# A change to a kernel

A Trainium2 kernel in Tile. Each change is traced through the code before it is run; then its result is given, and at the end why.

## The inputs

From the reference program:

~~~python
D_MODEL = 2048
BATCH = 1
SEQ = 256
DEPTH = 1
HEAD_DIM = 64
N_FOX_HEADS = 16
N_DIL_HEADS = 16
FOX_WIDTH = N_FOX_HEADS * HEAD_DIM
DIL_WIDTH = N_DIL_HEADS * HEAD_DIM
MIX_WIDTH = FOX_WIDTH + DIL_WIDTH
ROPE_THETA = 500000.0
ROPE_DIM = HEAD_DIM // 4
DILATED_PAIRS = ((128, 1), (512, 4), (2048, 16))
Q_BLOCK = 128
PEER_HEADS = 8
PEER_N_KEYS = 128
PEER_N_EXPERTS = PEER_N_KEYS * PEER_N_KEYS
PEER_KEY_DIM = 256
PEER_HALF = PEER_KEY_DIM // 2
PEER_TOPK = 16
PEER_TOKEN_BLOCK = 128
RMS_EPS = 1e-6
IN_COLS = 3 * FOX_WIDTH + N_FOX_HEADS + 3 * DIL_WIDTH
PLE_DIM = 256
D_CONV = D_MODEL // 2
CONV_K = 3
D_REC = D_MODEL // 2
HG_HEAD_DIM = 128
HG_HEADS = D_REC // HG_HEAD_DIM
HG_VDIM = D_REC // HG_HEADS
CHUNK = 64
EPS = 1e-6
LB_FLOOR = 1e-30
IN_SPLITS = [D_CONV, D_CONV, D_CONV, D_CONV,
             D_REC, D_REC, D_REC, D_REC,
             D_MODEL, D_MODEL]
IN_COLS_2 = sum(IN_SPLITS)
_drawn_inputs = setup_inputs
def setup_inputs(seed=0):
    out = dict(first_inputs(seed))
    for name, value in second_inputs(seed + 1).items():
        if name != "x":
            out[name + "_2"] = value
    return out
def setup_inputs(seed=0):
    import zlib
    import numpy as np
    out = dict(_drawn_inputs(seed))
    spreads = {}
    factors = {'fox_out_gain': 4.857,
     'dil_out_gain': 4.738,
     'ffn_norm_gain': 8.0,
     'final_norm_gain': 2.694,
     'norm_mix_g_2': 4.107,
     'hg_norm_g_2': 64.0,
     'ple_norm_g_2': 64.0,
     'final_norm_g_2': 7.724,
     'p_2': 8.0,
     'w_ple_gate_2': 8.0,
     'w_ple_proj_2': 8.0}
    for name, (base, spread) in spreads.items():
        noise = np.random.default_rng([zlib.crc32(name.encode()), seed]).standard_normal(out[name].shape)
        drawn = base * np.exp(spread * noise) if base else spread * noise
        out[name] = __import__('jax').numpy.asarray(drawn.astype(out[name].dtype))
    for name, factor in factors.items():
        out[name] = (out[name] * factor).astype(out[name].dtype)
    return out
~~~

## The kernel

This version passes the check below. Parts that the changes do not touch are left out, as marked.

~~~python
from collections import deque
from contextlib import ExitStack
import concourse.act_sets as act_sets
import concourse.bass as bass
import concourse.tile as tile
from concourse import mybir
from concourse._compat import with_exitstack
F32 = mybir.dt.float32
F32R = mybir.dt.float32r
BF16 = mybir.dt.bfloat16
I32 = mybir.dt.int32
U8 = mybir.dt.uint8
# ... lines 13 to 36 left out
class Stream:
    def __init__(self, k, units):
        self.k, self.units = k, units
        self.raw, self.w, self.done, self.i = {}, {}, 0, 0
    def _half(self, parts=1):
# ... lines 42 to 47 left out
        if i == 0:
            self.raw = k.p_raw.tile([128, 2080], F32, name="raw", tag="raw")
            for j in range(parts):
                s = slice(j * n // parts, (j + 1) * n // parts)
# ... lines 52 to 58 left out
        for s in (slice(0, m // 2), slice(m // 2, m)) if parts > 1 else (slice(0, m),):
            nc.scalar.copy(hi[:, s], r[:, s])
            nc.vector.tensor_sub(lo[:, s], r[:, s], hi[:, s].bitcast(F32))
        self.w.setdefault(u, []).append((hi, lo))
    def next(self):
        self.i += 1
        while self.done < min(2 * self.i + HL - 2, 2 * len(self.units)):
# ... lines 66 to 73 left out
def fm(k, acc, w, act, k0=0, nk=16, part=None):
    ah, al = act
    part = part or (0, nk)
    for j in range(*part):
        hi, lo = w[(j + k0) // 8]
        f = slice((j + k0) % 8 * 128, ((j + k0) % 8 + 1) * 128)
# ... lines 80 to 85 left out
def tm(k, accs, halves, act, kb, first, last, nk=2, n=512, off=0, pitch=None, final=True, toks=(0, 1)):
    ah, al = act
    pitch = pitch or n
    for i, (hi, lo) in enumerate(halves):
        for j in range(nk):
            m = slice(off + j * pitch, off + j * pitch + n)
            kk = kb + i * nk + j
            st, sp = first and i + j == 0, last and i == len(halves) - 1 and j == nk - 1
            for t in toks:
                ts = slice(t * 128, (t + 1) * 128)
# ... lines 96 to 100 left out
def rsqrt(k, out, x, eng=None):
# ... lines 102 to 108 left out
    for _ in range(3):
# ... lines 110 to 124 left out
def after(k, n, f):
    k.due.setdefault(k.tick + n, []).append(f)
def pump(k, n=1):
    for _ in range(n):
# ... lines 129 to 131 left out
        if k.bg:
            k.bg.popleft()()
def pump_by(k, us):
# ... lines 135 to 137 left out
    while k.bg and k.credit > 0:
# ... lines 139 to 143 left out
def drain(k):
    while k.bg or k.due:
# ... lines 146 to 196 left out
def attention(k, bias, qT, kT, v, mask, on_pair):
    nc = k.nc
    E, ET, OTp = {}, {}, {}
    def s1(h):
# ... lines 201 to 213 left out
        for t in range(2):
            s = slice(0, 128) if t == 0 else slice(128, 384)
            nc.vector.tensor_tensor_reduce(lg[:, s], ps[:, s], mask[:, s], 1.0, BIG, op0=OP.add,
                                           op1=OP.min, accum_out=st[:, t:t + 1])
        for t in range(2):
            s = slice(0, 128) if t == 0 else slice(128, 384)
# ... lines 220 to 222 left out
        for t in range(2):
            s = slice(0, 128) if t == 0 else slice(128, 384)
# ... lines 225 to 253 left out
def phase_attn(k, A):
    nc, st = k.nc, k.stream
    with ExitStack() as ctx:
# ... lines 257 to 291 left out
        for c in range(2):
# ... lines 293 to 316 left out
            fv_acc.append(accs)
# ... lines 318 to 430 left out
        for half in range(2):
# ... lines 432 to 437 left out
            for c in range(4):
# ... lines 439 to 445 left out
                if half:
                    sumsq_chunk(k, k.ss, c)
                    k.bg.append(lambda c=c: chunk_T(k, c, k.gn[:, G_FFN:G_FFN + 16]))
# ... lines 449 to 457 left out
def units_peer(A, k):
# ... lines 459 to 461 left out
    u += [(lambda raw, n=n, r=r: k.gather(raw, n, r), 2048) for n, (_, r) in enumerate(lists())]
    return u
def phase_peer(k, A):
# ... lines 465 to 469 left out
    with ExitStack() as ctx:
        pp = ctx.enter_context(k.tc.tile_pool(name="pp", bufs=1))
        early = ctx.enter_context(ExitStack())
        pw = early.enter_context(k.tc.tile_pool(name="pw", bufs=2))
# ... lines 474 to 536 left out
        slot, F, state = {}, [], {}
# ... lines 538 to 547 left out
        def to_slots():
# ... lines 549 to 560 left out
            for t in range(2):
                F.append(pp.tile([128, 128], F32, name="F%d" % t))
# ... lines 563 to 565 left out
        def ones_at(q):
            ts = slice(4 * q, 4 * q + 4)
            a = pw.tile([128, 4, 128], F32R, name="oa", tag="oa", bufs=3)
            e = pw.tile([128, 4, 128], F32, name="oe", tag="oe")
# ... lines 570 to 573 left out
        def gates_at(q):
            ts = slice(4 * q, 4 * q + 4)
# ... lines 576 to 581 left out
        def place(q):
# ... lines 583 to 585 left out
            ps = [bank(k, "bg") for _ in range(2)]
# ... lines 587 to 590 left out
            for j in range(2):
# ... lines 592 to 595 left out
                hot[q].append((o, v[:, 1]))
# ... lines 597 to 610 left out
        def used(g, x):
# ... lines 612 to 616 left out
            if g % 8 == 7:
                state["placed%d" % (g // 8)] = True
# ... lines 619 to 683 left out
        def lists_hot(q):
            cs = slice(4 * q, 4 * q + 4)
            a = (pp.tile([128, 4, 128], F32R, name="oa", tag="sl_g") if q % 4 == 3 else
                 pw.tile([128, 4, 128], F32R, name="oa", tag="oa", bufs=3))
            e = pw.tile([128, 4, KT], F32, name="oe", tag="oe")
# ... lines 689 to 694 left out
        def lists_keys(q):
            if q % 3 == 2:
                b = [pw.tile([128, 2, 2, KT], F32R, name="ob", tag="oh") for _ in range(2)]
# ... lines 698 to 732 left out
        Gs, late = [{}, {}], [deque(), deque()]
        def load_g(m, t, tag, bufs=1):
            gt = pp.tile([128, 8, 128], F32, name="gt", tag=tag, bufs=bufs)
            nc.gpsimd.dma_start(gt, g_d[8 * t:8 * t + 8, :, m * 128:(m + 1) * 128].rearrange("g p x -> p g x"))
            return gt.rearrange("p g (i t) -> p i g t", t=16)
        def times(gh, gt, j):
            x = gh.rearrange("p a (g t) -> p a g t", t=16)
            nc.gpsimd.tensor_mul(x, x, gt[:, (j % 2) * 4:(j % 2) * 4 + 4])
        def store(j, gh, ts):
            nc.gpsimd.dma_start(hm_d[1 + 512 * j:1 + 512 * (j + 1), ts].rearrange("(a p) t -> p a t", p=128), gh)
        lates = [0]
        def load_late(j, t):
            if j // 2 not in Gs[t]:
                Gs[t].clear()
                Gs[t][j // 2] = load_g(j // 2, t, "gst%d" % (j // 2 % 2) if t else "gtd", 1 if t else 2)
            x = pp.tile([128, 4, 128], F32, name="ght", tag="ght%d" % (lates[0] % 3))
            lates[0] += 1
            nc.gpsimd.dma_start(x, gh_d[j].rearrange("p (a t) -> p a t", t=256)[:, :, t * 128:(t + 1) * 128])
            return x, Gs[t][j // 2]
# ... lines 752 to 754 left out
        scaled = []
        pair = []
        for g in range(16):
            if g < 15:
                w = st.next()
                acc = bank(k, "acc")[:, :256]
            if g == 14:
                pair = [(acc, w), (bank(k, "acc")[:, :256], st.peek())]
                for q in range(4):
                    for o, x in pair:
                        fm(k, o, x, k.act, part=(4 * q, 4 * q + 4))
                    if q == 1:
                        st.used()
                        st.used()
                    qs = slice(4 * q, 4 * q + 4)
                    split(k, k.act[0][:, qs, :], k.act[1][:, qs, :], scaled.pop(0))
            elif g == 15:
                acc = pair[1][0]
            elif g == 0:
                fm(k, acc, w, k.act, part=(0, 12))
                drain(k)
                fm(k, acc, w, k.act, part=(12, 16))
                z0 = pw.tile([1, 256], F32, name="z0", tag="qT")
                nc.gpsimd.memset(z0, 0.0)
                nc.gpsimd.dma_start(hm_d[0:1, :], z0)
            else:
                fm(k, acc, w, k.act)
            if g == 1:
                ms = k.p_sm.tile([128, 2], F32, name="ms", tag="ms")
                mean_eps(k, ms, k.ss, D)
                rsqrt(k, r, ms)
            if g == 4:
                row_bc(k, Rb, r)
            qT = pw.tile([128, 256], F32, name="qT", tag="qT")
            nc.scalar.copy(qT, acc)
            if g < 2:
                pump(k)
            elif g < 14:
                pump_by(k, 3.2)
            else:
                pump(k)
            if 6 <= g <= 12 and g % 2 == 0:
                q = g // 2 - 3
                x = pw.tile([128, 4, 256], F32, name="xr", tag="ob" if q == 3 else "ghs", bufs=2 if q == 3 else 3)
                a, b = [o[:, 4 * q:4 * q + 4, :].bitcast(F32) for o in k.act]
                nc.gpsimd.tensor_add(x, a, b)
                nc.gpsimd.tensor_mul(x, x, Rb[:, None, :].to_broadcast([128, 4, 256]))
                scaled.append(x)
            k.bg.appendleft(step(0.0, lambda g=g, qT=qT: scores(g, qT)))
            if g % 2:
                k.bg.extend(topk_steps(g // 2))
        def prepare():
            def lag():
                return step(DV, lambda: None)
            yield step(0.7, last[0])
            for _ in range(3):
                yield step(0.3, lambda: None)
            yield step(2.0, gates)
            yield lag()
            yield step(0.6, to_slots)
            yield lag()
            yield step(1.4, lambda: ones_at(0))
            yield step(1.4, lambda: (ones_at(1), gates_at(0)))
            for q in range(65):
                yield step(2.9, lambda q=q: place_steps(q))
            yield lag()
            yield step(2.0, lists_flags)
            yield lag()
            yield step(0.2, lists_count)
            yield lag()
            yield step(0.2, lists_sum)
            yield lag()
            yield step(2.5, lists_over)
            yield step(3.0, lists_place)
            yield step(1.6, lists_split)
            yield step(1.7, lambda: lists_hot(0))
            yield step(1.7, lambda: (lists_hot(1), lists_keys(0)))
            for q in range(33):
                yield step(1.7, lambda q=q: lists_steps(q))
            yield lag()
# ... lines 835 to 840 stand in the diff
                return
            if "placed1" not in state:
                nc.scalar.dma_start(gh_d[j], gh.rearrange("p a t -> p (a t)"))
# ... lines 844 to 849 stand in the diff
                times(gh[:, :, t * 128:(t + 1) * 128], state["gt"][t], j)
            n = ORDER.index(j) + 1
            if n < 32 and ORDER[n] // 2 != j // 2:
                state["g"], state["gt"] = ORDER[n] // 2, [load_g(ORDER[n] // 2, t, "gtd", 2) for t in range(2)]
            if j == JS:
                hst = state["hst"] = pp.tile([128, 2, 4, 256], F32R, name="hst", tag="gst%d" % (JS // 2 % 2))
                after(k, 3, lambda: split(k, hst[:, 0], hst[:, 1], gh))
            else:
                store(j, gh, slice(0, 256))
        def catch_up(i):
            n = 0
            if "placed1" in state:
# ... lines 862 to 871 stand in the diff
                    j = late[t].popleft()
                    pend.append((j, t, load_late(j, t)))
        prev = None
        for i in range(NE):
            j, a = ORDER[i // 4], i % 4
            w = st.next()
            acc = bank(k, "acc")[:, :256]
            fm(k, acc, w, k.act)
            if a == 0:
                gh = pw.tile([128, 4, 256], F32, name="ghs", tag="ghs", bufs=3)
            if i:
                hidden(*prev)
            prev = (j, a, gh, acc)
            if i == NE - 1:
                hidden(*prev)
            pump_by(k, DV)
            catch_up(i)
            if i == NE - 5:
                drain(k)
        assert not k.bg and not late[0] and not late[1] and not pend
        early.close()
        pw = ctx.enter_context(k.tc.tile_pool(name="pu", bufs=2))
        ss = k.p_sm.tile([128, 2, 4], F32, name="ss", tag="ss")
        ss2 = k.p_sm.tile([128, 2, 4], F32, name="ss2", tag="ss2")
        k.ss, k.ss2 = ss, ss2
        def add(c):
            for t in range(2):
                hv = k.h[:, t, c * 512:(c + 1) * 512]
                nc.vector.tensor_add(hv, hv, accs[c][t])
        raws = {}
        def get(out, table, idx, n):
            nc.gpsimd.indirect_dma_start(out=out, out_offset=None, in_=table,
                                         in_offset=bass.IndirectOffsetOnAxis(ap=idx, axis=0),
                                         bounds_check=n - 1, oob_is_err=False)
        def gather(raw, n, r):
            get(raw, up, L["idx"][:, 0, r:r + 1], NE * 128)
            raws[n] = pw.tile([128, 256], F32, name="hr", tag="hr", bufs=4)
            get(raws[n], hm_d, L["idx"][:, 1, r:r + 1], JS * 512 + 1)
        k.gather = gather
        def overflow_tile(d, ex):
            ps = bank(k, "bg")
            for c in range(NE):
                a = pw.tile([128, 128], F32, name="xa", tag="xa")
                nc.vector.tensor_scalar(a, iota, d[:, c:c + 1], None, op0=OP.is_equal)
                nc.tensor.matmul(ps[:, :1], a, ex[:, c:c + 1], start=c == 0, stop=c == NE - 1)
            v = pp.tile([128, 1], F32, name="xv")
            nc.vector.tensor_copy(v, ps[:, :1])
            idx = indices(v, 1, "x")
            x = pw.tile([128, 2048], F32, name="xu", tag="xu", bufs=1)
            get(x, up, idx[:, 0, :], NE * 128)
            y = pw.tile([128, 256], F32, name="xh", tag="hr", bufs=4)
            get(y, hm_d, idx[:, 1, :], JS * 512 + 1)
            h = pw.tile([128, 2, 256], F32R, name="xs", tag="hh", bufs=3)
            split(k, h[:, 0], h[:, 1], y)
            for c in range(4):
                cs = slice(c * 512, (c + 1) * 512)
                w = pw.tile([128, 2, 512], F32R, name="xw", tag="xw", bufs=1)
                split(k, w[:, 0], w[:, 1], x[:, cs])
                for t in range(2):
                    ts = slice(t * 128, (t + 1) * 128)
                    o = bank(k, "bg")
                    for i, (p, q) in enumerate(((0, 0), (0, 1), (1, 0))):
                        nc.tensor.matmul(o, h[:, p, ts], w[:, q], start=i == 0, stop=i == 2)
                    nc.vector.tensor_add(k.h[:, t, cs], k.h[:, t, cs], o)
            nc.vector.tensor_scalar(d, d, -128.0, None, op0=OP.add)
        def overflow():
            d = L["d"]
            turns = nc.values_load(L["nx"][0:1, 1:2], min_val=0, max_val=NE)
            with k.tc.If(turns > 0):
                nc.vector.tensor_scalar(d, d, -128.0 * KT, None, op0=OP.add)
                ex = pw.tile([128, 128], F32, name="xe", tag="xe", bufs=1)
                nc.vector.tensor_scalar(ex, iota, 128.0, pi, op0=OP.mult, op1=OP.add)
                with k.tc.For_i(0, turns, 1) as _:
                    overflow_tile(d, ex)
        overflow()
        accs = [[bank(k, "bg" if c < 2 else "acc") for t in range(2)] for c in range(4)]
        Hs = {}
        def make_h(n, kind):
            h = Hs[n] = pw.tile([128, 2, 256], F32R, name="hh", tag="hh", bufs=3)
            rows(raws.pop(n), h[:, 0], h[:, 1], (slice(0, 128), slice(128, 256), slice(0, 256))[kind])
        seq = [(2, None)] * 4 + lists()
        N = len(seq)
        for i, (kind, _) in enumerate(seq):
# ... lines 955 to 958 left out
            if i < 4:
                hh, hl = state["hst"][:, 0, i], state["hst"][:, 1, i]
# ... lines 961 to 963 left out
            for s, (hi, lo) in enumerate(w):
                for cs in ((0, 1),) if i < N - 1 else ((0,), (1,)):
                    for t in toks:
                        ts = slice(t * 128, (t + 1) * 128)
# ... lines 968 to 987 left out
def phase_mix(k, A):
    nc, st = k.nc, k.stream
    with ExitStack() as ctx:
        p3 = ctx.enter_context(k.tc.tile_pool(name="p3", bufs=1))
        pw = ctx.enter_context(k.tc.tile_pool(name="p3w", bufs=2))
# ... lines 993 to 1004 left out
        with ExitStack() as c2:
            ph = c2.enter_context(k.tc.tile_pool(name="ph", bufs=1))
# ... lines 1007 to 1029 left out
            def gain(c):
                cs = slice(c * 512, (c + 1) * 512)
# ... lines 1032 to 1066 left out
            def io_evac(c, accs):
                cs = slice((c % 2) * 512, (c % 2 + 1) * 512)
                if c == 2:
                    ogs.append(ph.tile([128, 2, 1024], F32, name="og", tag="og"))
# ... lines 1071 to 1120 left out
            pend = [None]
            def diag(p):
                ps = bank(k, "bg")
                for i in range(2):
                    for t in range(2):
                        ts = slice(t * 128, (t + 1) * 128)
# ... lines 1127 to 1149 left out
            def prod(l):
                ps = bank(k, "bg")
                Qf, Kf = QK[0][l % 2], QK[1][l % 2]
                if l < 7:
                    for i in range(2):
                        for t in range(2):
                            ts = slice(t * 128, (t + 1) * 128)
# ... lines 1157 to 1161 left out
                else:
# ... lines 1163 to 1166 left out
                    after(k, 1, lambda p=pend[0]: out(p))
            def step(p, l):
                if pend[0] is not None:
# ... lines 1170 to 1173 left out
                if p < 4:
                    level(p, l)
                    pend[0] = p
            def out(p):
                ps = bank(k, "bg")
                for i in range(2):
                    h = 2 * p + i
                    hs = slice(h * 128, (h + 1) * 128)
# ... lines 1182 to 1231 left out
            k.bg.append(lambda: step(4, 0))
# ... lines 1233 to 1244 left out
            for g in range(8):
                z = []
                for s in range(4):
# ... lines 1248 to 1252 left out
                    z.append(zt)
# ... lines 1254 to 1270 left out
        with ExitStack() as c2:
            ph = c2.enter_context(k.tc.tile_pool(name="ph2", bufs=1))
# ... lines 1273 to 1277 left out
            for j in range(16):
                gt = pw.tile([128, 2, 256], F32, name="gt", tag="sgo")
                for s in range(2):
# ... lines 1281 to 1283 left out
                    z = gt[:, s, :]
# ... lines 1285 to 1287 left out
                for s in range(2):
                    acc = bank(k, "acc")[:, :256]
                    fm(k, acc, w, (ya, yb)[s], k0=8 * s, nk=8)
                    nc.vector.tensor_mul(gt[:, s, :], gt[:, s, :], acc)
                nc.gpsimd.tensor_add(gt[:, 0, :], gt[:, 0, :], gt[:, 1, :])
                split(k, mT[0][:, j, :], mT[1][:, j, :], gt[:, 0, :])
            ss = k.p_sm.tile([128, 2, 4], F32, name="ss", tag="ss")
            for c in range(4):
# ... lines 1296 to 1303 left out
                k.bg.append(lambda c=c: chunk_T(k, c, k.gn[:, G_PLE:G_PLE + 16]))
# ... lines 1305 to 1323 left out
            def pg_evac(c, accs, t):
                cs = slice(c * 512, (c + 1) * 512)
# ... lines 1326 to 1337 left out
            def scale_out(t):
                for c in range(4):
                    cs = slice(c * 512, (c + 1) * 512)
# ... lines 1341 to 1371 left out
    k.p_raw = ctx.enter_context(tc.tile_pool(name="p_raw", bufs=3))
# ... lines 1373 to 1498 left out
~~~

## The check

Each version is built for the chip and then run in the instruction-level simulator with its race detector on. The run must end, and the outputs must be finite and agree with the reference within bounds. A version can fail by a data race, a semaphore race, a deadlock, NaN or inf, wrong values, a read of memory that it has not written, or a refusal by the build. The simulator fills memory that was never written with NaN and refuses most reads of bytes that still belong to an earlier tile. Tile gives a tile its slot at its first write; tiles of one tag take their slots in the order in which the code first writes them, while other ready work may be reordered; a deadlock over slots is found when the kernel is built.

## Change 1, to the kernel above

~~~diff
--- before.py
+++ after.py
@@ -835,6 +835,10 @@
             yield step(1.5, lists_end)
         k.bg.extend(prepare())
         pend = deque()
+        def settle():
+            j, t, (x, gt) = pend.popleft()
+            times(x, gt, j)
+            store(j, x, slice(t * 128, (t + 1) * 128))
         def hidden(j, a, gh, acc):
             nc.scalar.activation(gh[:, a, :], acc, AF.Gelu_apprx_tanh)
             if a < 3:
@@ -844,6 +848,10 @@
                 late[0].append(j)
                 late[1].append(j)
                 return
+            while late[0] or any(t == 0 for _, t, _ in pend):
+                if not pend:
+                    pend.append((late[0][0], 0, load_late(late[0].popleft(), 0)))
+                settle()
             if state.get("g") != j // 2:
                 state["g"], state["gt"] = j // 2, [load_g(j // 2, t, "gtd", 2) for t in range(2)]
             for t in range(2):
@@ -862,10 +870,8 @@
                 n = -(-(len(late[0]) + len(late[1])) // max(1, NE - 6 - i))
             elif "placed0" in state and i % 3 < 2:
                 n = 1
-            while pend and (len(pend) > 1 or not late[0]):
-                j, t, (x, gt) = pend.popleft()
-                times(x, gt, j)
-                store(j, x, slice(t * 128, (t + 1) * 128))
+            while pend and (len(pend) > 1 or not late[0] and not (late[1] and "placed1" in state)):
+                settle()
             for _ in range(min(n, 2 - len(pend))):
                 t = 0 if late[0] else 1
                 if late[t] and "placed%d" % t in state:
~~~

### Trace

1. The diff, in order.
- Hunk 1 adds `settle()`: pop the oldest `pend` entry, `times` into `x`, `store` to `hm_d`. Tags `ght0..2`, `gtd`, `gst0/1`.
- Hunk 2 adds a loop in `hidden`, after the early return for `"placed1" not in state`. It finishes every t=0 entry before `load_g(..., "gtd", 2)`.
- Hunk 3 alters when `catch_up` finishes entries: one entry now stays while `late[1]` is non-empty and `placed1` is set.
- No PSUM bank or hand-written semaphore is touched.

2. `settle`. Its body is the three removed lines, with the same arguments. `pend` is a deque bound one line above and never rebound, so the closure mutates the same object; `j, t, x, gt` are locals of `settle`. `times` is `nc.gpsimd.tensor_mul(x, x, gt[...])` on SBUF fp32 tiles, legal on that engine, and `store` is a DMA issued from it. `catch_up` no longer assigns `j, t` in its while loop, but its for loop assigns both before use. In `hidden`, `j` is a parameter, and `any(t == 0 for _, t, _ in pend)` binds `t` only inside the generator. The later `times(..., state["gt"][t], j)` therefore keeps its own `j`.

3. The evaluation order of `pend.append((late[0][0], 0, load_late(late[0].popleft(), 0)))`. The tuple is built left to right: `late[0][0]` is read first, and `popleft` then returns that same number. With `late[0] = [18, 19]` the entry is `(18, 0, load of 18)`. No label is shifted by one.

4. Does the loop in `hidden` end? With `pend = [(17,0),(0,1)]` and `late[0] = [18]`: settle 17, settle 0, then `pend` is empty, load 18, settle it. Both conditions are now false. Every pass removes one entry, and nothing appends to `late[0]` inside it. The early return is the only place that appends, and it is no longer taken once `placed1` exists.

5. Why `gtd` matters. The tag has two slots, and `state["gt"]` takes both (t = 0 and 1). Under hunk 3 a t=0 entry can stay in `pend` beside a t=1 entry after `placed1`. Could `load_g` for `state["gt"]` then be written before the code that reads that old tile, so that a slot is needed whose release comes later? The loop of hunk 2 sits directly before that load and leaves no t=0 entry. Afterwards `late[0]` is empty for good, so `load_late(·, 0)` never asks for `gtd` again. The first post-`placed1` call with `a == 3` is also the first that loads `state["gt"]`, so no t=0 load competes with it. The cached `Gs[0]` entry is only a Python reference to a tile whose readers have all been issued. That cycle is shut.

6. t=0 entries among themselves. `catch_up` keeps at most two entries: after its while loop one may remain, and `min(n, 2 - len(pend))` adds one. Two entries need at most two `gtd` tiles, and there are two slots. In the loop of `hidden` each load is settled before the next.

7. `ght` slots. `lates[0] % 3` rotates three one-slot tags. Load m reuses the slot of load m-3. At most one older entry is unsettled when a load is written, and `pend` is FIFO, so m-3 and m-2 have already been multiplied and stored in code order. The reuse waits on issued instructions only.

8. `gst` slots, the new hold. First trips after `placed1` with n = 1 and an empty `pend`:
- load j=0 (pair 0, `gst0`), `pend=[0]`;
- next call: length 1 and `late[1]` non-empty, so nothing settles; load j=1, the same cached tile, `pend=[0,1]`;
- next: settle 0, load j=2 (pair 1, `gst1`), `pend=[1,2]`;
- next: settle 1, load 3; then settle 2, load 4 (pair 2, `gst0`), whose previous reader j=1 is already settled.

A later pair of equal parity comes only after the earlier one's entries are settled, provided neighbouring pairs in `late[1]` alternate in parity. `late[1]` follows `ORDER`, whose definition is left out. A neighbouring step between unequal pairs of the same parity would make the new `gst` tile wait for a multiply written after it, a deadlock at build. The printed lines show no such step.

9. `hst` takes `gst` of JS's parity and is first written three ticks after JS's `hidden`. The table `hm_d` is read with `JS * 512 + 1` rows and every other j is stored at `1 + 512 * j`, so with 32 values of j, JS is 31, tag `gst1`. JS must come after `placed1`, or it would go to `gh_d`. A late `gst1` load after `hst` would never get the slot, as `hst` is read only in the closing sequence. This depends on when `late[1]` empties, taken next.

10. Rate. Before, with `late[0]` empty, `pend` was emptied and up to two loads followed per call. Now one entry stays, so at most one load follows per call after the first. Does `assert not late[1] and not pend` still hold? DV is not printed. The place steps sum to 65 × 2.9 = 188 µs; at a few µs per trip, about 3 assumed, that is some 65 to 85 trips. At i = 80 about 20 entries wait in `late[1]`; the divisor is NE - 6 - 80 = 42, so n = ceil(20/42) = 1, already one per call. They are loaded by about i = 100. The limit, i + i/4 + 1 ≤ 127, permits `placed1` up to about i = 100. About 70 µs of list steps also come after placement and before the drain at NE - 5, which favours an early `placed1`. JS near the end is then clear of step 9, though the exact trip is unprinted.

11. The end. When the last `late[1]` entry has been loaded, the next call finds both queues empty, and the while condition empties `pend`. Before `placed1`, `late[1] and "placed1" in state` is false, so the old condition results exactly.

12. Data order. `gh_d[j]` is written by a ScalarE-issued DMA and read by one issued from GpSimd. The Trainium skill's DMA text says queue order gives no order between DMAs and a completion wait is needed; here the framework generates that wait from the tracked accesses, as for existing `load_late` calls. The `g_d` half needed for t=0 is complete, since the `hidden` loop runs only with `placed1`. The columns stored for t=0 and t=1 are disjoint, each j's rows are disjoint, and every j from the late queues is still stored once per t.

13. Weighing. No certain fault is found. The riskiest new access is the `gtd` load in `hidden` beside a held t=0 entry, closed by `while late[0] or any(t == 0 for _, t, _ in pend)`. What remains is a build deadlock over `gst` if `ORDER` breaks the parity alternation, or the assert if placement ends very late. The forecast is a pass.

Verdict before the run: it passes the check (chance of passing: 78 in 100).

### Result

The version passed the check. It also gave the right result on a Trainium2 chip.

## Why change 1 passed

A near version deadlocked:

~~~text
DeadlockException: Deadlock detected!
Tile gt_12816 (needed by I-12817, InstDMACopy from kernel.py::736) is waiting for a slot of tag 'gtd' of pool 'pp' (bufs=2); all of that tag's slots are held by gt_12677, gt_12814.
Tile ghs_13435 (needed by I-13520, InstActivation from kernel.py::839) is waiting for a slot of tag 'ghs' (without tag= or offset=, a tile's tag is its name) of pool 'pw' (bufs=3); all of that tag's slots are held by ghs_12536, ghs_12812, ghs_13112.
[cut]
~~~

From that version to this one:

~~~diff
--- before.py
+++ after.py
@@ -836,4 +836,8 @@
         k.bg.extend(prepare())
         pend = deque()
+        def settle():
+            j, t, (x, gt) = pend.popleft()
+            times(x, gt, j)
+            store(j, x, slice(t * 128, (t + 1) * 128))
         def hidden(j, a, gh, acc):
             nc.scalar.activation(gh[:, a, :], acc, AF.Gelu_apprx_tanh)
@@ -845,4 +849,8 @@
                 late[1].append(j)
                 return
+            while late[0] or any(t == 0 for _, t, _ in pend):
+                if not pend:
+                    pend.append((late[0][0], 0, load_late(late[0].popleft(), 0)))
+                settle()
             if state.get("g") != j // 2:
                 state["g"], state["gt"] = j // 2, [load_g(j // 2, t, "gtd", 2) for t in range(2)]
@@ -864,7 +872,5 @@
                 n = 1
             while pend and (len(pend) > 1 or not late[0] and not (late[1] and "placed1" in state)):
-                j, t, (x, gt) = pend.popleft()
-                times(x, gt, j)
-                store(j, x, slice(t * 128, (t + 1) * 128))
+                settle()
             for _ in range(min(n, 2 - len(pend))):
                 t = 0 if late[0] else 1
~~~

The fragile spot is tag `gtd`, two slots. `state["gt"]` loads two tiles in one go, so no earlier `gtd` tile may still have a reader written later. The widened `while` in `catch_up` lets a t=0 entry, whose multiply is unwritten, stay past the call that would have settled it before the change.

The near version has that widened `while` but not the loop in `hidden`. Its message says `gt_12816`, needed by `I-12817`, waits while `gt_12677` and `gt_12814` hold both slots. The ids fit the first `load_g` pair in `hidden`: `ghs_12812` is the new `gh`, `gt_12814` the t=0 tile, `gt_12816` the t=1 tile. `gt_12677` is likely the tile of a held t=0 entry; the cut message does not name its reader. The second wait, on `ghs`, likely follows, since the multiplies of `gh` need `gt_12816`.

The passing version puts `while late[0] or any(t == 0 for _, t, _ in pend):` before that load, so every t=0 multiply and store is written first. Later `late[1]` entries use `gst0` and `gst1`, never `gtd`. Before the change, `while pend and (len(pend) > 1 or not late[0]):` settled a leftover t=0 entry as soon as `late[0]` was empty. The deciding rule, that a tile's slot waits for the release of an earlier holder, comes from the message.

The trace in hindsight. The forecast was right. Step 5 decided it: it names the t=0 entry left in `pend`, the two `gtd` tiles of `state["gt"]`, and the loop that settles such entries first. The near run's message fits exactly that suspicion. Step 8 rested on `ORDER`, which is left out, and step 10 on a guessed DV of about 3. The pass settles both doubts for this schedule: no `gst` deadlock arose, and the assert on `late[1]` and `pend` held. How many trips were left at the end is not shown.

To carry over. When a change lets a queued entry keep a slot of a pool tag for longer, check each other load of that tag: where one engine issues both in the written order, as GpSimd does here under `tc.manual_schedule()`, the entry's last read must be written before a load that needs all the tag's slots.
